# A change to a kernel

A Trainium2 kernel in Tile. Each change is traced through the code before it is run; then its result is given, and at the end why.

## The inputs

From the reference program:

~~~python
D_MODEL = 1024
BATCH = 1
SEQ = 2048
DEPTH = 2
CHUNK = 64
MIX_WIDTH = D_MODEL
ATT_HEADS = 8
ATT_HEAD_DIM = 64
ATT_WIDTH = ATT_HEADS * ATT_HEAD_DIM
LEFT_CHUNKS = 8
BAND = (LEFT_CHUNKS + 1) * CHUNK
REL_CLIP = 256
RET_HEADS = 4
RET_HEAD_DIM = 128
RET_WIDTH = RET_HEADS * RET_HEAD_DIM
SPLIT_WIDTHS = (ATT_WIDTH, ATT_WIDTH, ATT_WIDTH, ATT_WIDTH,
                RET_WIDTH, RET_WIDTH, RET_WIDTH, RET_WIDTH)
IN_WIDTH = sum(SPLIT_WIDTHS)
EPS = 1e-6
ROPE_BASE = 10000.0
NEG_INF = -1e30
kernel_name = "hybrid_chunked_attn_retention"
_drawn_inputs = setup_inputs
def setup_inputs(seed: int = 0) -> dict:
    key = jax.random.key(seed)
    kx, kg, ki, ko, kb, kf = jax.random.split(key, 6)
    x = jax.random.normal(kx, (BATCH, SEQ, D_MODEL), jnp.float32)
    positions = jnp.arange(SEQ, dtype=jnp.int32)
    norm_gain = 1.0 + 0.02 * jax.random.normal(kg, (DEPTH, D_MODEL), jnp.float32)
    w_in = jax.random.normal(ki, (DEPTH, D_MODEL, IN_WIDTH), jnp.float32) * D_MODEL ** -0.5
    w_out = jax.random.normal(ko, (DEPTH, MIX_WIDTH, D_MODEL), jnp.float32) * MIX_WIDTH ** -0.5
    rel_bias = 0.1 * jax.random.normal(kb, (DEPTH, ATT_HEADS, 2 * REL_CLIP + 1), jnp.float32)
    final_gain = 1.0 + 0.02 * jax.random.normal(kf, (D_MODEL,), jnp.float32)
    return {"x": x, "positions": positions, "norm_gain": norm_gain, "w_in": w_in,
            "w_out": w_out, "rel_bias": rel_bias, "final_gain": final_gain}
def setup_inputs(seed=0):
    import zlib
    import numpy as np
    out = dict(_drawn_inputs(seed))
    spreads = {}
    factors = {'rel_bias': 8.0, 'final_gain': 2.703}
    for name, (base, spread) in spreads.items():
        noise = np.random.default_rng([zlib.crc32(name.encode()), seed]).standard_normal(out[name].shape)
        drawn = base * np.exp(spread * noise) if base else spread * noise
        out[name] = __import__('jax').numpy.asarray(drawn.astype(out[name].dtype))
    for name, factor in factors.items():
        out[name] = (out[name] * factor).astype(out[name].dtype)
    return out
~~~

## The kernel

This version passes the check below. Parts that the changes do not touch are left out, as marked.

~~~python
from contextlib import ExitStack
import concourse.bass as bass
import concourse.tile as tile
from concourse import mybir
from concourse.masks import make_identity
from concourse._compat import with_exitstack
F16 = mybir.dt.float16
BF16 = mybir.dt.bfloat16
F32 = mybir.dt.float32
I32 = mybir.dt.int32
AF = mybir.ActivationFunctionType
ALU = mybir.AluOpType
# ... lines 13 to 15 left out
P = 128
# ... lines 17 to 22 left out
def hybrid_trunk(ctx: ExitStack, tc: tile.TileContext, x, pos, gain, gcol, w_in, w_out, rel, fgain,
# ... lines 24 to 27 left out
    KT = D // P
# ... lines 29 to 31 left out
    act, dve, pool, pe, sp = nc.scalar, nc.vector, nc.gpsimd, nc.tensor, nc.sync
# ... lines 33 to 35 left out
    b1 = ctx.enter_context(tc.tile_pool(name="b1", bufs=1))
    b2 = ctx.enter_context(tc.tile_pool(name="b2", bufs=2))
    b3 = ctx.enter_context(tc.tile_pool(name="b3", bufs=3))
    hp = ctx.enter_context(tc.tile_pool(name="hp", bufs=NS))
    w4 = ctx.enter_context(tc.tile_pool(name="w4", bufs=3))
    gp = ctx.enter_context(tc.tile_pool(name="gp", bufs=5))
    dp = ctx.enter_context(tc.tile_pool(name="dp", bufs=1, space=DRAM))
    psD = ctx.enter_context(tc.tile_pool(name="psD", bufs=2, space=PSUM))
# ... lines 44 to 70 left out
    def tables(ns, wk):
# ... lines 72 to 111 left out
        if len(ns) > 1:
            later(7, lambda: store(1, ns[1]))
# ... lines 114 to 117 left out
    def norm_scale(sq, nm, ig=None, k=14):
# ... lines 119 to 171 left out
    def mul_cols(tag, a, b, c, nm, bufs=3):
# ... lines 173 to 188 left out
    def hT_of(l, n):
        if (l, n) not in hT:
            hT[l, n] = (hp.tile([P, KT, 512], F16, tag="hTh", name=f"hTh{l}_{n}"),
                        hp.tile([P, KT, 512], F16, tag="hTl", name=f"hTl{l}_{n}"))
        return hT[l, n]
    def row_pair(nm):
        return (b2.tile([P, 1280], F16, tag="sc", name=f"rh{nm}")[:, 0:D],
                b2.tile([P, 1280], F16, tag="pq", name=f"rl{nm}")[:, 0:D])
# ... lines 197 to 203 left out
    def transpose_rows(rows, dh, dl, turn=False):
        for d, r in ((dh, rows[0]), (dl, rows[1])):
            i = sp.dma_start_transpose(out=d, in_=r)
            if turn:
                in_turn(i)
    class Tok:
# ... lines 210 to 221 left out
        def tr(self):
            self.pt = []
            for h in range(2):
                pt = psR.tile([P, KT // 2, P], F32, tag="small", name=f"pt{self.nm}_{h}")
                for kt in range(KT // 2):
                    c = (h * KT // 2 + kt) * P
                    pe.transpose(pt[:, kt, :], self.x[:, c:c + P], ident)
# ... lines 229 to 249 left out
    def load_sec(src, nm, halves=False, turn=False):
        v = src.rearrange("(k p) c -> p k c", p=P)
        if not halves:
            st = w4.tile([P, KT, P], F32, tag="w4", name=f"st{nm}")
            i = sp.dma_start(st, v)
            if turn:
# ... lines 256 to 258 left out
        st = [b2.tile([P, 3 - i, 512], F16, tag=("rot2", "rot3")[i], name=f"st{nm}_{i}") for i in range(2)]
# ... lines 260 to 275 left out
    def allsum(mb, nm, lo=2.0 ** -60, ps=None):
# ... lines 277 to 302 left out
    class Sections:
        def __init__(self, l, s, g, halves=False):
            g.msk = b2.tile([P, P], F32, tag="msk", name=f"msk{l}_{s}")
# ... lines 306 to 311 left out
            g.h = b3.tile([P, 4, KT, P], F16, tag="wh", name=f"wh{self.nm}")
            g.l = b3.tile([P, 4, KT, P], F16, tag="wl", name=f"wl{self.nm}")
# ... lines 314 to 364 left out
    def prep_V(l, s, g):
        nm = f"V{l}_{s}"
        g.vh = b3.tile([P, KT, 512], F16, tag="wh", name=f"wh{nm}")
        g.vl = b3.tile([P, KT, 512], F16, tag="wl", name=f"wl{nm}")
        c0 = s * P
        sts = []
        def ld(j):
            o = VSEC[j] * 512 + c0
            sts.append(load_sec(w_in[l, :, o:o + P], f"{nm}{j}", turn=j == 2))
# ... lines 374 to 382 left out
        later(5, lambda: ld(2))
# ... lines 384 to 412 left out
        nm = f"O{l}"
# ... lines 414 to 440 left out
    def prep_O(l, g, go):
        nm = f"O{l}_0"
        g.vh = b3.tile([P, KT, 512], F16, tag="wh", name=f"wh{nm}")
        g.vl = b3.tile([P, KT, 512], F16, tag="wl", name=f"wl{nm}")
# ... lines 445 to 454 left out
    def rel_reverse():
# ... lines 456 to 458 left out
        anti = b1.tile([P, KT, P], F16, tag="ktok", name="anti").rearrange("p k c -> p (k c)").bitcast(F32)[:, 0:P]
# ... lines 460 to 507 left out
    def flow(k=0):
        if len(pipe) > k:
            pipe.pop(0)()
    deferred = []
    def later(k, fn):
        deferred.append([k, fn])
# ... lines 514 to 522 left out
    def in_order(apart, terms):
        return [(kt, w) for w in terms for kt in range(KT)] if apart else [(kt, w) for kt in range(KT) for w in terms]
    def dense_T(l, s, n, g, st):
        hh, hl = hT[l, n]
        nm = f"{l}_{s}_{n}"
# ... lines 528 to 535 left out
        first = (l, s, n) == (0, 0, 0)
        def soon(fn):
            if first:
                fn()
            else:
                later(1, fn)
        def evacuate(j, ps):
            if j == 0:
                st.q = b2.tile([P, 2, 2, 512], F16, tag="q", name=f"q{nm}")
                qq = b1.tile([P, 2, 512], F16, tag="qq", name=f"qq{nm}")
# ... lines 546 to 555 left out
            elif j == 1:
                st.k = b3.tile([P, 2, 512], F16, tag="k", name=f"k{nm}")
                kk = b1.tile([P, 2, 512], F16, tag="swp", name=f"kk{nm}")
# ... lines 559 to 567 left out
            else:
                w = 5 - j
                rot = b2.tile([P, w, 512], F16, tag=f"rot{j}", name=f"rot{nm}_{j}")
# ... lines 571 to 575 left out
                def swap(rot=rot, raw=raw, j=j):
# ... lines 577 to 579 left out
                    def turn():
                        pool.tensor_tensor(raw, raw, st.tabc, op=ALU.mult)
                        pool.tensor_tensor(swp, swp, st.tabs, op=ALU.mult)
                        pool.tensor_tensor(raw, raw, swp, op=ALU.add)
# ... lines 584 to 589 left out
                    def tokens():
                        st.kt = b1.tile([P, KT, P], F16, tag="ktok", name=f"kt{nm}")
                        sp.dma_start_transpose(out=st.kt, in_=rot.rearrange("p a c -> p (a c)"))
                    if not first:
                        plan = {3: turn, 6: upper, 7: lower, **({9: third} if j == 2 else {10: tokens})}
                    elif j == 2:
                        plan = {4: turn, 11: upper, 12: lower, 13: third}
                    else:
                        plan = {3: turn, 5: upper, 6: lower, 7: tokens}
                    for k_, fn in plan.items():
                        later(k_, fn)
                if j == 2:
                    st.rq = rot
                    swap()
                    if first:
                        later(1, tab_load)
                else:
                    st.rk = rot
                    later(9 if first else 3, swap)
        if first:
            ps, terms = {}, ((g.h, hh), (g.h, hl), (g.l, hh))
            def part(j, a, w):
# ... lines 612 to 618 left out
                for kt in range(KT):
                    pe.matmul(ps[j][:, cs], w_[:, j, kt, :], h_[:, kt, cs], start=(k0 == 0 and kt == 0),
                              stop=(k0 == 2 and kt == KT - 1))
            st.terms = {}
            st.part, st.evacuate = part, lambda j: evacuate(j, ps[j])
            yield
            return
        for j in range(4):
            if j == 2:
                tab_load()
            ps = psD.tile([P, 512], F32, tag="dense", name=f"dT{nm}_{j}")
            while g.tdone <= j:
                assert bg
                pull(1)
            m = 0
            for kt, (w_, h_) in in_order(j == 0, ((g.h, hh), (g.l, hh), (g.h, hl))):
                pe.matmul(ps, w_[:, j, kt, :], h_[:, kt, :], start=(m == 0), stop=(m == 23))
                m += 1
                if m in (8, 16):
                    yield
            evacuate(j, ps)
            yield
    def dense_V(l, s, n, g, st):
        hh, hl = hT[l, n]
        nm = f"{l}_{s}_{n}"
        st.v = b3.tile([P, 4, 2, 129], F16, tag="v", name=f"v{nm}")
        pool.memset(st.v[:, :, :, 64:65], 1.0)
        st.rv, st.g = [], []
        while g.vdone < 4:
            assert bg
            pull(1)
        for a in range(4):
            ps = psD.tile([P, 512], F32, tag="dense", name=f"dV{nm}_{a}")
            m = 0
            for kt, (w_, h_) in in_order(a == 0, ((g.vh, hh), (g.vh, hl), (g.vl, hh))):
                pe.matmul(ps, h_[:, kt, a * P:(a + 1) * P], w_[:, kt, :], start=(m == 0), stop=(m == 23))
                m += 1
                if m in (8, 16):
                    yield
            rv = gp.tile([P, 3, P], F16, tag="rv", name=f"rv{nm}_{a}")
            gt = gp.tile([P, 256], F32, tag="gt", name=f"gt{nm}_{a}")
            pv_ = ps[:, 0:P].rearrange("p (h d) -> p h d", h=2)
            vh_ = st.v[:, a, :, 0:64]
            act.activation(vh_, pv_, AF.Copy, scale=2.0 ** -16)
            act.activation(gt, ps[:, 256:512], AF.Tanh, scale=g.ugh[:, 0:1])
            act.activation(rv[:, 0], ps[:, P:256], AF.Copy, scale=g.urv[:, 0:1])
            act.activation(rv[:, 2], rv[:, 0], AF.Copy, scale=2.0 ** -11)
            def rests(a=a, ps=ps, pv_=pv_, vh_=vh_, rv=rv, gt=gt):
                dve.scalar_tensor_tensor(out=st.v[:, a, :, 65:129], in0=pv_, scalar=2.0 ** -16, in1=vh_,
                                         op0=ALU.mult, op1=ALU.subtract)
                dve.scalar_tensor_tensor(out=rv[:, 1], in0=ps[:, P:256], scalar=g.urv[:, 0:1], in1=rv[:, 0],
                                         op0=ALU.mult, op1=ALU.subtract)
                dve.scalar_tensor_tensor(out=gt, in0=gt, scalar=1.0, in1=ps[:, 256:512], op0=ALU.add, op1=ALU.mult)
            later(1, rests)
            st.rv.append(rv)
            st.g.append(gt)
            yield
    def attention(l, s, n, g, st, prev):
        units = []
        for a in range(4):
            for hx in range(2):
                units.append((a, hx))
        ya = {}
        def qk(a, hx):
            u = St()
            u.a, u.hx = a, hx
            u.nm = f"{l}_{s}_{n}_{a}_{hx}"
            u.nb = nb = min(5, 4 * n + a + 1)
            u.w = w = nb * P
            u.kts = [(st if t // 4 == n else prev, t % 4) for t in range(4 * n + a + 1 - nb, 4 * n + a + 1)]
            S = psS.tile([P, 1024], F32, tag="S", name=f"S{u.nm}")
            cs = slice(a * P, (a + 1) * P)
            cuts = sorted({0, nb} | {j for j in range(nb) if u.kts[j] == (st, 0) or j == 4})
            for j0, j1 in zip(cuts, cuts[1:]):
                q_, a_ = u.kts[j0]
                k_ = q_.k[:, hx, a_ * P:(a_ + j1 - j0) * P]
                o = S[:, j0 * P:j1 * P]
                pe.matmul(o, st.q[:, hx, 0, cs], k_, start=True, stop=False)
                pe.matmul(o, st.q[:, hx, 1, cs], k_, start=False, stop=True)
            v = b2.tile([P, 640], F32, tag="sc", name=f"sc{u.nm}")[:, 0:w]
            m = b2.tile([P, 1], F32, tag="mq", name=f"mq{u.nm}")
            dve.tensor_tensor_reduce(out=v, in0=S[:, 0:w], in1=g.bias[hx][:, 640 - w:640], scale=1.0, scalar=-3.0e38,
                                     op0=ALU.add, op1=ALU.max, accum_out=m)
            dve.tensor_scalar(m, m, g.nc[:, 0:1], LN_PSC, op0=ALU.mult, op1=ALU.add)
            act.activation(v, v, AF.Exp, bias=m[:, 0:1], scale=g.c[:, 0:1])
            pq = b2.tile([P, 1280], F16, tag="pq", name=f"pq{u.nm}")
            act.activation(pq[:, 0:w], v, AF.Copy)
            pool.tensor_tensor(pq[:, w:2 * w], v, pq[:, 0:w], op=ALU.subtract)
            u.p = b2.tile([P, 10, P], F16, tag="pT", name=f"pT{u.nm}")[:, 0:2 * nb, :]
            later(1, lambda: sp.dma_start_transpose(out=u.p, in_=pq[:, 0:2 * w]))
            return u
        def pv(u):
            t = 4 * n + u.a
            if u.hx == 0:
                ya[u.a] = psR.tile([P, 2, 256], F32, tag="small", name=f"o{u.nm}")
            o = ya[u.a]
            for b, (q_, a_) in enumerate(u.kts):
                v_ = q_.v[:, a_, u.hx, :]
                pe.matmul(o[:, u.hx, 0:129], u.p[:, b, :], v_, start=(b == 0), stop=False)
                pe.matmul(o[:, u.hx, 0:65], u.p[:, u.nb + b, :], v_[:, 0:65], start=False, stop=(b == u.nb - 1))
            if u.hx == 0:
                return
            y = b2.tile([P, 2, 64], F32, tag="ya", name=f"ya{u.nm}")
            rl = b2.tile([P, 2, 1], F32, tag="rl", name=f"rl{u.nm}")
            def out_():
                w = o[:, :, 192:256]
                dve.reciprocal(rl, o[:, :, 64:65])
                dve.tensor_copy(y, o[:, :, 65:129])
                dve.tensor_tensor(w, y, o[:, :, 0:64], op=ALU.add)
                dve.scalar_tensor_tensor(out=w, in0=w, scalar=g.ka[:, 0:1], in1=rl.to_broadcast([P, 2, 64]), op0=ALU.mult,
                                         op1=ALU.mult)
                dve.tensor_tensor(y, w, st.g[u.a][:, 0:P].rearrange("p (h d) -> p h d", h=2), op=ALU.mult)
                yf = y.rearrange("p h d -> p (h d)")
                later(1, lambda: in_turn(sp.dma_start(y_d[t][:, s * P:(s + 1) * P], yf)))
            later(1, out_)
# ... lines 734 to 741 stand in the diff
                if r % 3 == 2:
                    pipe.append(lambda u=u: pv(u))
                yield
    def products(out_, pairs):
        for i, (w_, m_) in enumerate(pairs):
            pe.matmul(out_, w_, m_, start=(i == 0), stop=(i + 1 == len(pairs)))
    def upper_of(dst, src):
        act.activation(dst[:, 0], src, AF.Copy, scale=2.0 ** -11)
    def rest_of(dst, src):
        dve.scalar_tensor_tensor(out=dst[:, 1], in0=dst[:, 0], scalar=-2.0 ** 11, in1=src, op0=ALU.mult, op1=ALU.add)
    def retention(l, s, n, g, st):
        for a in range(4):
            t = 4 * n + a
            nm = f"{l}_{s}_{t}"
            cs = slice(a * P, (a + 1) * P)
            last = t == NT - 1
            r1 = psR.tile([P, 512], F32, tag="small", name=f"r1{nm}")
            products(r1[:, 0:P], [(st.rk[:, i, cs], st.rq[:, j, cs]) for i, j in ((0, 0), (0, 1), (1, 0))])
            dT = b1.tile([P, 2, P], F16, tag="dT", name=f"dT{nm}")
            later(1, lambda r1=r1: dve.tensor_tensor(r1[:, P:2 * P], r1[:, 0:P], g.msk, op=ALU.mult))
            later(2, lambda dT=dT, r1=r1: upper_of(dT, r1[:, P:2 * P]))
            later(3, lambda dT=dT, r1=r1: rest_of(dT, r1[:, P:2 * P]))
            yield
            r2 = psR.tile([P, 512], F32, tag="small", name=f"r2{nm}")
            rv = st.rv[a]
            terms = [(dT[:, 0], rv[:, 0]), (dT[:, 0], rv[:, 1])]
            if t > 0:
                sh = ring["halves"]
                terms += [(st.rq[:, 0, cs], sh[:, 0]), (st.rq[:, 1, cs], sh[:, 0]), (st.rq[:, 2, cs], sh[:, 1])]
            products(r2[:, 0:P], terms + [(dT[:, 1], rv[:, 2])])
            if not last:
                kh, kl = st.kt[:, a, :], st.kt[:, 4 + a, :]
                products(r2[:, P:2 * P], [(kh, rv[:, 0]), (kh, rv[:, 1]), (kl, rv[:, 0])])
                if t == 0:
                    ring["state"] = b1.tile([P, P], F32, tag="state", name=f"state{nm}")
                ns = ring["state"]
                sh = ring["halves"] = b1.tile([P, 2, P], F16, tag="sh", name=f"sh{nm}")
                def add(r2=r2, ns=ns, t=t):
                    if t > 0:
                        dve.scalar_tensor_tensor(out=ns, in0=r2[:, P:2 * P], scalar=2.0 ** (-7 - s), in1=ns,
                                                 op0=ALU.mult, op1=ALU.add)
                    else:
                        dve.tensor_scalar(ns, r2[:, P:2 * P], 2.0 ** (-7 - s), None, op0=ALU.mult)
                later(1, add)
                later(2, lambda sh=sh, ns=ns: upper_of(sh, ns))
                later(3, lambda sh=sh, ns=ns: rest_of(sh, ns))
                later(4, lambda ns=ns: act.activation(ns, ns, AF.Copy, scale=(1.0 - 2.0 ** (-5 - s)) ** P))
            ss = b2.tile([P, 1], F32, tag="rss", name=f"rss{nm}")
            def fin(t=t, a=a, r2=r2, ss=ss, nm=nm):
                y = b1.tile([P, P], F32, tag="yr", name=f"yr{nm}")
                dve.scalar_tensor_tensor(out=y, in0=r2[:, 0:P], scalar=ss[:, 0:1], in1=st.g[a][:, P:256],
                                         op0=ALU.mult, op1=ALU.mult)
                later(1, lambda: in_turn(sp.dma_start(y_d[t][:, 512 + s * P:512 + (s + 1) * P], y)))
            def root(ss=ss, fin=fin):
                dve.tensor_scalar(ss, ss, g.ra[:, 0:1], g.re[:, 0:1], op0=ALU.mult, op1=ALU.add)
                pool.tensor_tensor(ss, ss, mhalf, op=ALU.pow)
                later(2, fin)
            later(1, lambda r2=r2, ss=ss: act.activation(r2[:, 2 * P:3 * P], r2[:, 0:P], AF.Square,
                                                         accum_out=ss))
            later(2, root)
            yield
    def y_load(l, t):
        u = St()
        u.nm = f"y{l}_{t}"
        u.t = t
        if t < 8:
            u.y = w4.tile([P, D], F32, tag="w4", name=f"yy{u.nm}")
        else:
            u.y = b2.tile([P, D], F32, tag="q", name=f"yy{u.nm}")
        i = sp.dma_start(u.y, y_d[t])
        if t > 1:
            in_turn(i)
        return u
    def x_load(l, u):
        if l + 1 == DEPTH or u.t < 12:
            f = (hT[l, 0] if l + 1 == DEPTH else hT_of(l + 1, NS - 1))[u.t // 2 % 2].rearrange("p k c -> p (k c)").bitcast(F32)
            u.x = f[:, u.t % 2 * D:(u.t % 2 + 1) * D]
        else:
            u.x = w4.tile([P, D], F32, tag="w4", name=f"xx{u.nm}")
        i = sp.dma_start(u.x, x[u.t * P:(u.t + 1) * P, :] if l == 0 else x_d[u.t])
        if u.t:
            in_turn(i)
    def y_squares(l, u):
# ... lines 825 to 836 left out
    def y_turn(u, end=False):
        if u.t + 1 == NT:
            u.h, u.lo = (b2.tile([P, 10, P], F16, tag="pT", name=f"y{c}{u.nm}")[:, 0:KT, :] for c in "hl")
        else:
            u.h = b1.tile([P, KT, P], F16, tag=("tabc", "qq")[u.t % 2], name=f"yh{u.nm}")
            u.lo = b1.tile([P, KT, P], F16, tag=("tabs", "swp")[u.t % 2], name=f"yl{u.nm}")
# ... lines 843 to 855 left out
        nm = f"n{l}_{t}"
# ... lines 857 to 862 left out
            u.x = xt if rows else psS.tile([P, D], F32, tag="S", name=f"xn{nm}")
            dve.scalar_tensor_tensor(out=u.x, in0=xt, scalar=u.rs[:, 0:1], in1=gains[l].b, op0=ALU.mult, op1=ALU.mult)
        def upper():
            u.rows = rows or row_pair(nm)
            rows_hi(u.rows, u.x)
        def lower():
            rows_lo(u.rows, u.x)
        for f, fn in (("q", sq), ("r", root), ("m", mul), ("u", upper), ("l", lower),
                      ("x", lambda: transpose_rows(u.rows, hh, hl))):
            steps[f"n{f}{t}"] = fn
    def final_part(t, xt, c):
        cols = (slice(0, 512), slice(512, 896), slice(896, 1024))[c]
        part = xt[:, cols]
        junk = psS.tile([P, D], F32, tag="S", name=f"fj{t}_{c}")[:, 0:cols.stop - cols.start]
        ss = b2.tile([P, 1], F32, tag="ss", name=f"ssf{t}_{c}", bufs=4)
        if c == 0:
            act.activation(junk, part, AF.Square, scale=D ** -0.5, accum_out=ss)
            dve.tensor_scalar(ss, ss, EPS, None, op0=ALU.add)
            ring["fss"] = ss
            pool.tensor_tensor(part, part, ring["fg"][:, cols], op=ALU.mult)
            return
        dve.tensor_tensor_reduce(out=junk, in0=part, in1=part, scale=1.0 / D, scalar=ring["fss"][:, 0:1], op0=ALU.mult,
                                 op1=ALU.add, accum_out=ss)
        ring["fss"] = ss
        if c == 1:
            return
        rs = b2.tile([P, 1], F32, tag="rs", name=f"rsf{t}", bufs=4)
        pool.tensor_tensor(rs, ss, mhalf, op=ALU.pow)
        lo, hi = xt[:, 0:512], xt[:, 512:1024]
        dve.scalar_tensor_tensor(out=hi, in0=hi, scalar=rs[:, 0:1], in1=ring["fg"][:, 512:1024], op0=ALU.mult,
                                 op1=ALU.mult)
        act.activation(lo, lo, AF.Copy, scale=rs[:, 0:1])
        sp.dma_start(out[t * P:(t + 1) * P, :], xt)
    def wout(l, go, gc, us, wT=None):
        end = l + 1 == DEPTH
        halves = [(t, c) for t in range(NT) for c in range(2)]
        if not end:
            halves[-3], halves[-2] = halves[-2], halves[-3]
        events = {}
        for r in range(6 * NT):
            T, i = divmod(r, 6)
            t, c = halves[r // 3]
            u = us[t]
            if ring["att_done"] and i % 3 == 1:
                flow()
            for fn in events.pop(r, ()):
                fn()
            if end:
                if i == 0 and 0 < T < NT - 1:
                    rows_lo(us[T + 1].rows, us[T + 1].y, us[T + 1].sy)
                if i == 1 and T + 1 < NT:
                    y_turn(us[T + 1], True)
                if r == 0 or (i == 3 and T + 3 < NT):
                    us.append(y_load(l, T + 3 if r else 2))
                if i == (3 if T == 0 else 1) and T + 1 < NT:
                    x_load(l, us[T + 1])
                if T + 2 < NT:
                    v = us[T + 2]
                    if i == 3:
                        y_squares(l, v)
                    if i == 4:
                        y_scale(v, go)
                    if i == 5:
                        rows_hi(v.rows, v.y, v.sy)
            if r // 3 == 2 * NT - 1 and end:
                for m in range(16 * (i % 3), 16 * (i % 3) + 16):
                    kt, w = divmod(m % 24, 3)
                    q = m // 24
                    c0, cn = ((0, 384), (384, 128))[q]
                    h_, w_ = ((u.h, gc[c].vh), (u.h, gc[c].vl), (u.lo, gc[c].vh))[w]
                    if m % 24 == 0:
                        ps = psD.tile([P, 512], F32, tag="dense", name=f"dO{l}_{t}_{c}_{q}")
                    pe.matmul(ps[:, 0:cn], h_[:, kt, :], w_[:, kt, c0:c0 + cn], start=(m % 24 == 0), stop=(m % 24 == 23))
                    if m % 24 == 23:
                        xs = u.x[:, 512 + c0:512 + c0 + cn]
                        dve.scalar_tensor_tensor(out=xs, in0=ps[:, 0:cn], scalar=u.sc[:, 0:1], in1=xs, op0=ALU.mult,
                                                 op1=ALU.add)
                        final_part(t, u.x, 1 + q)
                yield
                continue
            if i % 3 == 0:
                ps = psD.tile([P, 512], F32, tag="dense", name=f"dO{l}_{t}_{c}")
            for m in range(8 * (i % 3), 8 * (i % 3) + 8):
                kt, w = divmod(m, 3)
                h_, w_ = ((u.h, gc[c].vh), (u.h, gc[c].vl), (u.lo, gc[c].vh))[w]
                pe.matmul(ps, h_[:, kt, :], w_[:, kt, :], start=(m == 0), stop=(m == 23))
            if i % 3 == 2:
                xs = u.x[:, c * 512:(c + 1) * 512]
                keep(dve.scalar_tensor_tensor(out=xs, in0=ps, scalar=u.sc[:, 0:1], in1=xs, op0=ALU.mult, op1=ALU.add))
                if end and t + 1 == NT:
                    final_part(t, u.x, 0)
                if c == 1:
                    if not end:
                        sp.dma_start(x_d[t], u.x)
                        rows = [w_[:, 2 + t % 2].rearrange("p k c -> p (k c)") for w_ in (wT.g.h, wT.g.l)]
                        residual(l + 1, t, u.x, rows if t < 4 else None)
                    elif t + 1 < NT:
                        final(t, u.x, lambda k, fn, r=r: events.setdefault(r + k, []).append(fn))
            yield
        yield
    bg = []
    tab_done = set()
    def push(gen, steps):
        bg.append([gen, steps])
    def pull(k):
        for _ in range(k):
            while bg:
                try:
                    next(bg[0][0])
                    bg[0][1] -= 1
                    break
                except StopIteration:
                    bg.pop(0)
    def drain(gen):
        for _ in gen:
            pass
    groups = {}
    def grp(l, s):
        if (l, s) not in groups:
            groups[l, s] = Grp()
        return groups[l, s]
    def run(gen, att, thirds):
        left = thirds
        for _ in gen:
            tick()
            before, behind = next(ring["listed"], ("", ""))
            do(before)
            if att[0] is not None and next(att[0], att) is att:
                att[0] = None
            ring["att_done"] = att[0] is None
            do(behind)
            todo = sum(max(b[1], 0) for b in bg)
            if todo == 0 and bg:
                todo = 1
            if bg:
                pull(min(-(-todo // max(left, 1)), todo))
            left -= 1
    def norm_steps(ts, spaces, rows):
        def load(u, k):
            u.x = spaces[k] if spaces else w4.tile([P, D], F32, tag="w4", name=f"xin{u.t}")
            if not spaces:
                sp.dma_start(u.x, x[u.t * P:(u.t + 1) * P, :])
        def sq(u, k):
            u.h = [h_[:, :, u.t % 4 * P:(u.t % 4 + 1) * P] for h_ in hT_of(0, u.t // 4)]
            u.ss = squares(u.x.rearrange("p (k c) -> p k c", c=P), u.nm, u.h[0])
        def root(u, k):
            u.rs = rms_of(u.ss, gains[0].m, gains[0].e, u.nm)
        def mul(u, k):
            dve.scalar_tensor_tensor(out=u.x, in0=u.x, scalar=u.rs[:, 0:1], in1=gains[0].b, op0=ALU.mult, op1=ALU.mult)
        def hi(u, k):
            u.rows = rows[k % 2]
            rows_hi(u.rows, u.x)
        def lo(u, k):
            rows_lo(u.rows, u.x)
        def dma(u, k):
            transpose_rows(u.rows, *u.h)
        for k, t in enumerate(ts):
            u = St()
            u.t, u.nm = t, f"n0_{t}"
            for f, fn in (("in", load), ("sq", sq), ("rs", root), ("mul", mul), ("hi", hi), ("lo", lo), ("dma", dma)):
                steps[f"x{f}{t}"] = lambda fn=fn, u=u, k=k: fn(u, k)
    def weight_steps():
        g = grp(0, 1)
        w = Sections(0, 1, g)
        nm = "V0_1"
        cv, sts, m, iv, vcv = [None] * 4, [], [None] * 4, [None] * 3, [None] * 4
        def thi(j):
            cv[j] = w.split(j)
            next(cv[j])
        def v_init():
            g.vh = b3.tile([P, KT, 512], F16, tag="wh", name=f"wh{nm}")
            g.vl = b3.tile([P, KT, 512], F16, tag="wl", name=f"wl{nm}")
# ... lines 1035 to 1062 left out
    def layer_steps(l, go, gO, us):
        g = grp(l + 1, 0)
        w, cv, ocv, vcv, ost, m, iv = [], [None] * 4, [None] * 4, [None] * 4, [], [None] * 4, [None] * 3
        nm, no = f"V{l + 1}_0", f"O{l}_1"
        sts = []
        def oload(j):
            o = gO[1]
            if j == 0:
                o.vh = b3.tile([P, KT, 512], F16, tag="wh", name=f"wh{no}")
                o.vl = b3.tile([P, KT, 512], F16, tag="wl", name=f"wl{no}")
# ... lines 1073 to 1089 left out
        def vsq(j):
            if j == 0:
                g.vh = b3.tile([P, KT, 512], F16, tag="wh", name=f"wh{nm}")
                g.vl = b3.tile([P, KT, 512], F16, tag="wl", name=f"wl{nm}")
# ... lines 1094 to 1169 left out
    t0 = tables((0,), [gp.tile([P, 256], F32, tag="gt", name=f"wk{i}") for i in range(4)])
# ... lines 1171 to 1190 left out
    for nm in "gs W0 gb x0 rl x1 x2 inv pos x3 W1 W2 dc W3 V0 msk V1 x6 V2 V3 x5 x7 x4".split():
# ... lines 1192 to 1197 left out
    g00.vh = b3.tile([P, KT, 512], F16, tag="wh", name="whV0_0")
    g00.vl = b3.tile([P, KT, 512], F16, tag="wl", name="wlV0_0")
# ... lines 1200 to 1202 left out
    of = {"W0": ("W0", 0), "W1": ("W1", 0), "W2": ("W2", 0), "W3": ("W2", 1),
          "V0": ("V0", 0), "V1": ("V0", 1), "V2": ("V2", 0), "V3": ("V2", 1)}
# ... lines 1205 to 1252 left out
        for nm in names.split():
# ... lines 1254 to 1309 left out
    for l in range(DEPTH):
        gO = [Grp(), Grp()]
        go = Grp()
        for s in range(NSW):
            g = grp(l, s)
            for n in range(NS):
                first = (l, s, n) == (0, 0, 0)
                if not first:
# ... lines 1318 to 1322 left out
                if n == 0 and not first:
                    bs, bt = bias_scratch(l, s), bias_tiles(l, s, g)
                    later(3, lambda bs=bs: next(bs))
                    for k in (7, 11, 17, 21):
                        later(k, lambda bt=bt: next(bt))
                if (l, s) == (0, 0) and 0 < n < NS - 1:
                    pairs = [xs0[0], w4.tile([P, D], F32, tag="w4", name="rows8") if n == 1 else xs0[1]]
                    pairs = [(w_[:, 0:D], w_[:, D:2 * D]) for w_ in (r_.bitcast(F16) for r_ in pairs)]
# ... lines 1331 to 1334 left out
                if (l, s, n) == (0, 1, 2):
                    for l_ in range(1, DEPTH):
                        gr = gain_scale(l_)
                        later(2, lambda gr=gr: next(gr))
                        later(10, lambda gr=gr: next(gr))
                        later(18, lambda gr=gr: next(gr))
# ... lines 1341 to 1356 left out
                if not first:
# ... lines 1358 to 1362 left out
                if first:
# ... lines 1364 to 1430 left out
~~~

## The check

Each version is built for the chip and then run in the instruction-level simulator with its race detector on. The run must end, and the outputs must be finite and agree with the reference within bounds. A version can fail by a data race, a semaphore race, a deadlock, NaN or inf, wrong values, a read of memory that it has not written, or a refusal by the build. The simulator fills memory that was never written with NaN and refuses most reads of bytes that still belong to an earlier tile. Tile gives a tile its slot at its first write; tiles of one tag take their slots in the order in which the code first writes them, while other ready work may be reordered; a deadlock over slots is found when the kernel is built.

## Change 1, to the kernel above

~~~diff
--- before.py
+++ after.py
@@ -734,8 +734,10 @@
         ret = retention(l, s, n, g, st)
         rounds_ret = (5, 10, 10, 14, 14, 18, 18, 23) if (l, s, n) == (0, 0, 0) else [6 * a + b for a in range(4) for b in (0, 5)]
         for i, (a, hx) in enumerate(units):
-            flow(1)
+            if i == 0:
+                flow(1)
             u = qk(a, hx)
+            flow(2)
             for r in range(3 * i, 3 * i + 3):
                 for _ in range(rounds_ret.count(r)):
                     next(ret, None)
~~~

### Trace

1. Diff in order.
   - `flow(1)` before `qk` is now kept only for `i == 0`.
   - `flow(2)` is added after `u = qk(a, hx)`, for every unit.
   - Both alter only when `pv` is issued. The tiles concerned are those `pv` reads or writes: `pT` (b2), `v` (b3), `gt` (gp, 5 slots), `small` in `psR`, `ya`, `rl`, `g.ka`, and the `y_d` rows. No shape or index changes.

2. Order of pops, by hand. `flow(k)` pops one entry if `len(pipe) > k`.
   - Before, unit i popped pv(i-2) ahead of `qk(i)`.
   - Now, from an empty pipe, units 0, 1 and 2 pop nothing, leaving [0,1,2]. Unit 3 runs qk3, sees length 3 and pops 0. Unit 7 pops 4, leaving [5,6,7].
   - The next attention at i=0: `flow(1)` pops 5, qk runs, `flow(2)` sees length 2 and does nothing; the append gives [6,7,8]. At i=1 it pops 6.
   - The lag is therefore three units, and each pv is still called once and in order.

3. Does `pT` with two slots survive a lag of three? The write is `later(1, lambda: sp.dma_start_transpose(out=u.p, ...))`, one tick after qk. The transpose of unit 2 comes in round 7 and needs unit 0's slot, but pv(0) is traced in round 9. The slot wait thus points at a later-traced instruction. pv(0) needs its own `u.p`, `q_.v` and a `small` slot, and none of these comes from transpose 2. The matmuls are on PE and the transpose on SP, so pv(0) is ready while transpose 2 waits. The wait costs time and closes no cycle.

4. Does qk(i), now ahead of pv(i-3), need something pv(i-3) frees? It writes S, `sc`, `mq` and `pq`. `pq(i)` replaces `pq(i-2)`, freed by transpose i-2, which needs pv(i-4), issued a unit earlier. S and `sc` are freed by the reduction and the activations of earlier units. `qk` depends on no pending pv.

5. `small` order. Retention runs at rounds 6a and 6a+5. A new `ya` now opens in odd units: r1(a) at 6a, ya at 6a+3, r2(a) at 6a+5, then pv(odd) closes ya at 6a+6, ahead of r1(a+1). Taken with two slots, although the `psR` line is left out: ya follows r2(a-1), freed by `fin`; r2(a) follows r1(a), freed by `rest_of`; r1(a+1) follows ya, whose `out_` is queued at the same unit. `fin` needs `yr`, freed by a store traced before the blocked transpose. No cycle appears.

6. `gt` has five slots. Next chunk's tile a=3 replaces this chunk's a=2, last read in `out_` of unit 5. The Tanh for a=3 falls near round 23 and pv(5) now comes in round 24, `out_` in 25. `rests` for a=3, in round 24 on DVE, waits for that Tanh and is traced before `out_`. On a strictly trace-ordered DVE this would be a cycle: rests, Tanh, slot, `out_`, behind rests.

7. Does it close? The tag's first writes keep code order; other ready work may be reordered. `out_` of unit 5 depends on its own ya, on old `st.g[2]`, on `g.ka`, and on the `ya` and `rl` slots. None comes from the new `gt`. pv(5)'s transpose needed pv(3), popped in unit 6. So `out_` is ready while rests is not, and can be scheduled ahead of it. This is the tightest place, and no cycle over slots is printed.

8. `v`: the memset for chunk n+1 comes near round 13 and replaces v(n-2), last read by pv(7) of attention n-1, now popped at unit 2 of attention n, round 6 or so. That precedes the memset.

9. PSUM groups: hx=0 ends with `stop` before hx=1 begins `start` in the same bank. The order of the two is unchanged, so the Trainium skill's rule on a later first matmul clearing bits of an open group is not touched.

10. Tail. In `wout`, `if ring["att_done"] and i % 3 == 1: flow()` pops 5, 6, 7 near rounds 25, 28 and 31. In the last layer `y_load(l, T + 3 ...)` reaches t=14 and 15 at T=11 and 12, rounds 69 and 75, after the stores are traced, so the DRAM read follows the write. The listed steps of the other layer and the lines after 1364 are left out.

11. Weighing: values and pv order are unchanged, and Tile orders every new reuse. What remains is a slot deadlock, most likely around `gt` or `pT`, and each printed chain ends in an instruction that is ready. The riskiest access is the Tanh write into the fifth-slot `gt`, closed by `out_` needing nothing from it. The forecast is a pass, slower at most, with deadlock as the alternative.

Verdict before the run: it passes the check (chance of passing: 66 in 100).

### Result

The version deadlocked.

~~~text
DeadlockException: Deadlock detected!
Tile msk0_2_3825 (needed by I-3826, InstDMACopy from kernel.py::315) is waiting for a slot of tag 'msk' of pool 'b2' (bufs=2); all of that tag's slots are held by msk0_0_154, msk0_1_1580.
Tile xin15_1847 (needed by I-1848, InstDMACopy from kernel.py::1006) is waiting for a slot of tag 'w4' of pool 'w4' (bufs=3); all of that tag's slots are held by xin12_1649, xin13_1666, xin14_1742.
Tile gt0_0_1_3_1555 (needed by I-1557, InstActivation from kernel.py::663) is waiting for a slot of tag 'gt' of pool 'gp' (bufs=5); all of that tag's slots are held by gt0_0_0_2_919, gt0_0_0_3_968, gt0_0_1_0_1302, gt0_0_1_1_1399, gt0_0_1_2_1488.
Tile dT0_0_2_1_1670 (needed by I-1671, InstMatmult from kernel.py::635) is waiting for a slot of tag 'dense' of pool 'psD' (bufs=2); all of that tag's slots are held by dT0_0_2_0_1586, dV0_0_1_3_1502.
If the tiles on a line above must be live at the same time, raise bufs= for their tag or give some of them another tag.
  line 1429, in kernel: with _tile.TileContext(nc) as tc:
~~~

## Trying a fix

Step 6 found it; step 7 wrongly dismissed it. I-1557 waits in gt0_0_1_3_1555 for gt0_0_0_2_919, which needs unit 5's `out_`; dV0_0_1_3_1502 therefore holds dT0_0_2_1_1670 back. `flow(2)` is at fault: `u` is appended afterwards, so `flow(1)` after `qk` restores lag two.

~~~diff
--- before.py
+++ after.py
@@ -738,5 +738,5 @@
                 flow(1)
             u = qk(a, hx)
-            flow(2)
+            flow(1)
             for r in range(3 * i, 3 * i + 3):
                 for _ in range(rounds_ret.count(r)):
~~~

Unit 7 now pops pv(5) in round 21 and `out_` follows in round 22, before round 23's Tanh needs its slot. pv(i-2) also precedes transpose i, so two `pT` slots suffice. No space is added. From unit 1 on, `qk` still precedes `pv`. The remaining risk is a slot order in left-out lines that this swap within a round upsets; it looks small. Chance of passing: 90 in 100.

The patched version passed the check.

The run bears out that `flow(2)` was the fault: this line alone was altered and the build no longer deadlocks. It does not show which engine's order closed the wait. The patch cures the fault; the patched version was not run on a chip. It gives up the third unit of lag but keeps `pv` behind `qk` from unit 1 on. No other printed place needs the same mending.

## Why change 1 failed

A slot is free only when all the readers of its old tile have run. With a fixed count of slots, the last read should therefore be issued before the write that takes the slot again, unless nothing holds the read behind that write. By the code's round counts, change 1 issues the last read of tile a=2, `out_` of unit 5, in round 25, after round 23's Tanh, which needs its slot. These counts, and those of the fix, also rest on left-out lines: the body of `tick` and the lines that pair attention with the next chunk's dense work are not printed. Before the change, a lag of two units put that read one round ahead of the Tanh. The message does not name the link that closes the wait.

On a chip. The build stops while the instructions are being ordered, so no program exists and nothing reaches a chip.

The trace in hindsight. The forecast was wrong at step 7. Step 6 had the right tile, order and possible cycle ("rests, Tanh, slot, `out_`, behind rests"). Step 7 then closed it with "So `out_` is ready while rests is not, and can be scheduled ahead of it". That work may be reordered was read as a promise that this `out_` would pass the earlier instructions; no printed line makes that so. Whether DVE order was the closing link, as step 6 supposed, stays likely rather than shown.

The `bufs=5` count gave the warning: chunk 0's tiles a=2 and a=3 plus chunk 1's a=0, 1 and 2 make five, so the Tanh for a=3 needs tile a=2 already read out.

Step 11's "each printed chain ends in an instruction that is ready" fails with step 7. Step 3 also accepts a slot released by a later-traced instruction; the message lists no `pT` wait, so that step is not refuted, and the patch removes the case. Step 5's "Retention runs at rounds 6a and 6a+5" leaves out the separate list in `rounds_ret` for `(0, 0, 0)`, but no `small` wait is listed, so the omission is not shown to matter. Step 6's round 24 for `rests` does not fit its other rounds: `run` calls `tick()` after the dense step and before the attention step, so if `out_` follows `pv` by one round, `rests` falls in round 23. It still comes before `out_`. Step 4 leaves out that the subtraction on `pool` is the last reader of `sc`; its conclusion does not turn on that. The pop counts in step 2 recount correctly.

To carry over. When a change delays a consumer in a software pipeline, check for each pooled tile it reads that the last read is still issued before the write that needs the slot again. Where it is not, show that nothing holds the read behind that write; permission to reorder alone does not show it.
